# Retiming of the prologue loads, the attention and bias pipeline, and the block-boundary normalisation in the two-layer backbone kernel

A Trainium2 kernel in Tile, reviewed for correctness before it was run.

## The reference

~~~python
import jax, jax.numpy as jnp
from jax import lax
import numpy as np
D_MODEL = 2048
BATCH = 1
SEQ = 256
DEPTH = 2
GRID_W = 64
CTX_LEN = 256
NA_HEADS = 8
HEAD_DIM = 128
NA_WIDTH = NA_HEADS * HEAD_DIM
CONV_CH = D_MODEL - NA_WIDTH
CONV_K = 3
WIN_ROWS = 8
WIN_COLS = 16
EVEN_IN = 3 * NA_WIDTH + 3 * CONV_CH
EVEN_SPLITS = (NA_WIDTH, 2 * NA_WIDTH, 3 * NA_WIDTH, 3 * NA_WIDTH + CONV_CH, 3 * NA_WIDTH + 2 * CONV_CH)
CHUNK = 128
SG_WIDTH = D_MODEL
SG_GROUPS = 16
SG_GROUP_DIM = SG_WIDTH // SG_GROUPS
FFN_HIDDEN = ((8 * D_MODEL // 3 + 255) // 256) * 256
EPS = 1e-6
NEG_INF = -1e30
kernel_name = "hybrid_natten_shortconv_gmlp_dit"
def rmsnorm(x, g):
    xf = x.astype(jnp.float32)
    y = xf * lax.rsqrt(jnp.mean(xf * xf, axis=-1, keepdims=True) + EPS)
    return (y * g.astype(jnp.float32)).astype(x.dtype)
def layernorm(x, g, b):
    xf = x.astype(jnp.float32)
    mu = jnp.mean(xf, axis=-1, keepdims=True)
    var = jnp.mean(jnp.square(xf - mu), axis=-1, keepdims=True)
    y = (xf - mu) * lax.rsqrt(var + EPS)
    return (y * g.astype(jnp.float32) + b.astype(jnp.float32)).astype(x.dtype)
def ada_mods(cond, w, b):
    m = jax.nn.silu(cond) @ w + b
    return jnp.split(m[:, None, :], 6, axis=-1)
def modulate(h, shift, scale):
    return h * (1.0 + scale) + shift
def heads(t):
    b, l, _ = t.shape
    return t.reshape(b, l, NA_HEADS, HEAD_DIM).transpose(0, 2, 1, 3)
def merge_heads(t):
    b, h, l, d = t.shape
    return t.transpose(0, 2, 1, 3).reshape(b, l, h * d)
def neighbourhood_attention(q, k, v, k_ctx, v_ctx, rpb, rows):
    b, h, s, d = q.shape
    kr = min(WIN_ROWS, rows)
    r = jnp.arange(rows)
    row_start = jnp.clip(r - kr // 2, 0, rows - kr)
    row_idx = row_start[:, None] + jnp.arange(kr)[None, :]
    col = jnp.arange(GRID_W)
    col_start = jnp.clip(col - WIN_COLS // 2, 0, GRID_W - WIN_COLS)
    col_mask = (col[None, :] >= col_start[:, None]) & (col[None, :] < col_start[:, None] + WIN_COLS)
    mask = jnp.tile(col_mask, (1, kr))
    qg = q.reshape(b, h, rows, GRID_W, d)
    kg = k.reshape(b, h, rows, GRID_W, d)[:, :, row_idx].reshape(b, h, rows, kr * GRID_W, d)
    vg = v.reshape(b, h, rows, GRID_W, d)[:, :, row_idx].reshape(b, h, rows, kr * GRID_W, d)
    dr = row_idx - r[:, None] + (WIN_ROWS - 1)
    dc = jnp.clip(col[None, :] - col[:, None], -(WIN_COLS - 1), WIN_COLS - 1) + (WIN_COLS - 1)
    bias = rpb[:, dr[:, None, :, None], dc[None, :, None, :]]
    bias = bias.reshape(h, rows, GRID_W, kr * GRID_W).astype(jnp.float32)
    scale = d ** -0.5
    s_loc = jnp.einsum('bhrqd,bhrkd->bhrqk', qg, kg).astype(jnp.float32) * scale + bias
    s_loc = jnp.where(mask, s_loc, NEG_INF)
    s_ctx = jnp.einsum('bhrqd,bhld->bhrql', qg, k_ctx).astype(jnp.float32) * scale
    p = jax.nn.softmax(jnp.concatenate([s_loc, s_ctx], axis=-1), axis=-1).astype(v.dtype)
    p_loc, p_ctx = p[..., :kr * GRID_W], p[..., kr * GRID_W:]
    out = (jnp.einsum('bhrqk,bhrkd->bhrqd', p_loc, vg)
           + jnp.einsum('bhrql,bhld->bhrqd', p_ctx, v_ctx))
    return out.reshape(b, h, s, d)
def context_attention(q, k, v):
    s = jnp.einsum('bhqd,bhkd->bhqk', q, k).astype(jnp.float32) * (q.shape[-1] ** -0.5)
    p = jax.nn.softmax(s, axis=-1).astype(v.dtype)
    return jnp.einsum('bhqk,bhkd->bhqd', p, v)
def short_gated_conv(u, gate_b, gate_c, w_conv):
    z = gate_c * u
    zp = jnp.pad(z, ((0, 0), (1, 1), (0, 0)))
    y = zp[:, :-2] * w_conv[0] + zp[:, 1:-1] * w_conv[1] + zp[:, 2:] * w_conv[2]
    return gate_b * y
def even_mixer(hx, hc, w_in, w_out, rpb, w_conv, rows, ctx_out):
    qx, kx, vx, bx, cx, ux = jnp.split(hx @ w_in, EVEN_SPLITS, axis=-1)
    if ctx_out:
        qc, kc, vc, bc, cc, uc = jnp.split(hc @ w_in, EVEN_SPLITS, axis=-1)
    else:
        kc, vc = jnp.split(hc @ w_in[:, NA_WIDTH:3 * NA_WIDTH], 2, axis=-1)
    kc_h, vc_h = heads(kc), heads(vc)
    attn_x = neighbourhood_attention(heads(qx), heads(kx), heads(vx), kc_h, vc_h, rpb, rows)
    mix_x = jnp.concatenate([merge_heads(attn_x), short_gated_conv(ux, bx, cx, w_conv)], axis=-1) @ w_out
    if not ctx_out:
        return mix_x, None
    attn_c = context_attention(heads(qc), kc_h, vc_h)
    mix_c = jnp.concatenate([merge_heads(attn_c), short_gated_conv(uc, bc, cc, w_conv)], axis=-1) @ w_out
    return mix_x, mix_c
def odd_mixer(h, w_in, w_out, ln_g, ln_b, w_s, b_s):
    z = jax.nn.gelu(h @ w_in)
    u, v = jnp.split(z, 2, axis=-1)
    v = layernorm(v, ln_g, ln_b)
    b, l, _ = v.shape
    n = l // CHUNK
    vg = v.reshape(b, n, CHUNK, SG_GROUPS, SG_GROUP_DIM)
    mixed = jnp.einsum('gts,bnsgc->bntgc', w_s, vg) + b_s.T[None, None, :, :, None]
    return (u * mixed.reshape(b, l, SG_WIDTH)) @ w_out
def swiglu(h, w_gate, w_up, w_down):
    return (jax.nn.silu(h @ w_gate) * (h @ w_up)) @ w_down
def setup_inputs(seed: int = 0) -> dict:
    key = jax.random.key(seed)
    ks = jax.random.split(key, 24)
    n_even = (DEPTH + 1) // 2
    n_odd = DEPTH // 2
    f32 = jnp.float32
    def nrm(k, shape, scale):
        return jax.random.normal(k, shape, f32) * scale
    return {
        "x": nrm(ks[0], (BATCH, SEQ, D_MODEL), 1.0),
        "c": nrm(ks[1], (BATCH, D_MODEL), 1.0),
        "ctx": nrm(ks[2], (BATCH, CTX_LEN, D_MODEL), 1.0),
        "c_ctx": nrm(ks[3], (D_MODEL,), 1.0),
        "ada_w": nrm(ks[4], (DEPTH, D_MODEL, 6 * D_MODEL), 0.5 * D_MODEL ** -0.5),
        "ada_b": nrm(ks[5], (DEPTH, 6 * D_MODEL), 0.02),
        "norm_mix_g": 1.0 + nrm(ks[6], (DEPTH, D_MODEL), 0.02),
        "norm_ffn_g": 1.0 + nrm(ks[7], (DEPTH, D_MODEL), 0.02),
        "ffn_w_gate": nrm(ks[8], (DEPTH, D_MODEL, FFN_HIDDEN), D_MODEL ** -0.5),
        "ffn_w_up": nrm(ks[9], (DEPTH, D_MODEL, FFN_HIDDEN), D_MODEL ** -0.5),
        "ffn_w_down": nrm(ks[10], (DEPTH, FFN_HIDDEN, D_MODEL), FFN_HIDDEN ** -0.5),
        "even_w_in": nrm(ks[11], (n_even, D_MODEL, EVEN_IN), D_MODEL ** -0.5),
        "even_w_out": nrm(ks[12], (n_even, NA_WIDTH + CONV_CH, D_MODEL), (NA_WIDTH + CONV_CH) ** -0.5),
        "rpb": nrm(ks[13], (n_even, NA_HEADS, 2 * WIN_ROWS - 1, 2 * WIN_COLS - 1), 0.1),
        "conv_w": nrm(ks[14], (n_even, CONV_K, CONV_CH), CONV_K ** -0.5),
        "odd_w_in": nrm(ks[15], (n_odd, D_MODEL, 2 * SG_WIDTH), D_MODEL ** -0.5),
        "odd_w_out": nrm(ks[16], (n_odd, SG_WIDTH, D_MODEL), SG_WIDTH ** -0.5),
        "sg_ln_g": 1.0 + nrm(ks[17], (n_odd, SG_WIDTH), 0.02),
        "sg_ln_b": nrm(ks[18], (n_odd, SG_WIDTH), 0.02),
        "sg_w": nrm(ks[19], (n_odd, SG_GROUPS, CHUNK, CHUNK), CHUNK ** -0.5),
        "sg_b": 1.0 + nrm(ks[20], (n_odd, SG_GROUPS, CHUNK), 0.02),
        "final_norm_g": 1.0 + nrm(ks[21], (D_MODEL,), 0.02),
    }
def reference(x, c, ctx, c_ctx, ada_w, ada_b, norm_mix_g, norm_ffn_g, ffn_w_gate, ffn_w_up,
              ffn_w_down, even_w_in, even_w_out, rpb, conv_w, odd_w_in, odd_w_out,
              sg_ln_g, sg_ln_b, sg_w, sg_b, final_norm_g):
    rows = x.shape[1] // GRID_W
    for i in range(DEPTH):
        j = i // 2
        ctx_needed = any(l % 2 == 0 for l in range(i + 1, DEPTH))
        sh_x, sc_x, g_x, shf_x, scf_x, gf_x = ada_mods(c, ada_w[i], ada_b[i])
        sh_c, sc_c, g_c, shf_c, scf_c, gf_c = ada_mods(c_ctx[None], ada_w[i], ada_b[i])
        hx = modulate(rmsnorm(x, norm_mix_g[i]), sh_x, sc_x)
        need_hc = (i % 2 == 0) or ctx_needed
        hc = modulate(rmsnorm(ctx, norm_mix_g[i]), sh_c, sc_c) if need_hc else None
        if i % 2 == 0:
            mix_x, mix_c = even_mixer(hx, hc, even_w_in[j], even_w_out[j], rpb[j], conv_w[j],
                                      rows, ctx_needed)
        else:
            mix_x = odd_mixer(hx, odd_w_in[j], odd_w_out[j], sg_ln_g[j], sg_ln_b[j], sg_w[j], sg_b[j])
            mix_c = (odd_mixer(hc, odd_w_in[j], odd_w_out[j], sg_ln_g[j], sg_ln_b[j], sg_w[j], sg_b[j])
                     if ctx_needed else None)
        x = x + g_x * mix_x
        hx = modulate(rmsnorm(x, norm_ffn_g[i]), shf_x, scf_x)
        x = x + gf_x * swiglu(hx, ffn_w_gate[i], ffn_w_up[i], ffn_w_down[i])
        if ctx_needed:
            ctx = ctx + g_c * mix_c
            hc = modulate(rmsnorm(ctx, norm_ffn_g[i]), shf_c, scf_c)
            ctx = ctx + gf_c * swiglu(hc, ffn_w_gate[i], ffn_w_up[i], ffn_w_down[i])
    return rmsnorm(x, final_norm_g)
_first_inputs = setup_inputs
def setup_inputs(seed=0):
    import zlib
    import numpy as np
    out = dict(_first_inputs(seed))
    spreads = {}
    factors = {'norm_mix_g': 4.555,
     'norm_ffn_g': 22.014,
     'rpb': 64.0,
     'sg_ln_g': 64.0,
     'sg_ln_b': 64.0,
     'sg_b': 64.0,
     'final_norm_g': 7.391}
    for name, (base, spread) in spreads.items():
        noise = np.random.default_rng([zlib.crc32(name.encode()), seed]).standard_normal(out[name].shape)
        drawn = base * np.exp(spread * noise) if base else spread * noise
        out[name] = __import__('jax').numpy.asarray(drawn.astype(out[name].dtype))
    for name, factor in factors.items():
        out[name] = (out[name] * factor).astype(out[name].dtype)
    return out
_narrow_inputs = setup_inputs
def setup_inputs(seed=0):
    out = dict(_narrow_inputs(seed))
    wider = {'sg_ln_g': 6.27, 'sg_ln_b': 6.39, 'sg_b': 6.42, 'final_norm_g': 3.02}
    for name, times in wider.items():
        mean = out[name].mean()
        out[name] = (mean + times * (out[name] - mean)).astype(out[name].dtype)
    return out
_drawn_inputs = setup_inputs
def setup_inputs(seed=0):
    import zlib
    import numpy as np
    out = dict(_drawn_inputs(seed))
    spreads = {}
    factors = {}
    for name, (base, spread) in spreads.items():
        noise = np.random.default_rng([zlib.crc32(name.encode()), seed]).standard_normal(out[name].shape)
        drawn = base * np.exp(spread * noise) if base else spread * noise
        out[name] = __import__('jax').numpy.asarray(drawn.astype(out[name].dtype))
    for name, factor in factors.items():
        out[name] = (out[name] * factor).astype(out[name].dtype)
    return out
~~~

## The kernel before

This version passed the check below.

Parts that the change does not touch are left out, as marked.

~~~python
from contextlib import ExitStack
import concourse.bass as bass
import concourse.tile as tile
from concourse import mybir
from concourse.masks import make_identity
from concourse._compat import with_exitstack
F32 = mybir.dt.float32
F32R = mybir.dt.float32r
AF = mybir.ActivationFunctionType
ALU = mybir.AluOpType
AX = mybir.AxisListType
PSUM = bass.MemoryType.PSUM
P = 128
D = 2048
KT = 16
TOK = 256
HEADS = 8
GRID = 64
ROWS = 4
KR = 4
RPB_R, RPB_C = 15, 31
HID = 5632
HT = HID // P
NB_H = HID // 512
EPS = 1e-6
NEG = -1e30
C_C, C_CTX, C_ADAB, C_GMIX, C_GFFN, C_CONV, C_SGB = 0, 16, 32, 224, 256, 288, 312
NCOL = 328
LAG = 5
TW, TWA = 4, 3
HI_LEAD, DMA_LEAD, LEAD_IN = 8, 13, 14
RATE_SH, RATE_V1, RATE_EARLY, RATE_LATE = 1.5, 1.25, 0.88, 0.6
HOMES = {0: (1, 2, 1, 2), 1: (0, 0, 0, 1), 2: (0, 0, 1, 2)}
LEAD_AT = range(-14, -8), range(-8, -3), range(-3, 0)
X_AT = {0: (0,), 1: (1, 2), 2: (3, 4), 3: (5, 6), 4: (7,)}
FIRST_WAIT, KV_WAIT, X1_WAIT, ROW_WAIT = 2, 3, 4, 6
QUIET, LN_QUIET = (10, 5), (32, 39)
N_SPARE, SPARE_LEAD = 2, 12
NORM_WAIT = 4
def seq(text):
    return [[(a[0], int(a[1])) for a in step.split()] for step in text.split(",")]
NORM_SEQ = seq("T0 T1, E0 E1, T2 T3, E2 E3"), seq("T0, E0 T1, E1 T2, E2 T3, E3")
ACT_N = 1,
ATT_AT = (20, 6), (83, 5)
B_RAW, B_HL, B_ADA, B_STG = 4, 6, 3, 7
@with_exitstack
def tile_backbone(
    ctx: ExitStack,
    tc: tile.TileContext,
    cols: bass.AP,
    xT: bass.AP,
    cT: bass.AP,
    x: bass.AP,
    ada_sc: bass.AP,
    ada_sh: bass.AP,
    ada_rest0: bass.AP,
    ada_rest1: bass.AP,
    c_row: bass.AP,
    w_in: bass.AP,
    w_out0: bass.AP,
    rpb: bass.AP,
    w_gate: bass.AP,
# ... lines 63 to 71 left out
):
    nc = tc.nc
    const = ctx.enter_context(tc.tile_pool(name="const", bufs=1))
    big = ctx.enter_context(tc.tile_pool(name="big", bufs=6))
    rawp = ctx.enter_context(tc.tile_pool(name="rawp", bufs=B_RAW))
    hip = ctx.enter_context(tc.tile_pool(name="hip", bufs=B_HL))
    lop = ctx.enter_context(tc.tile_pool(name="lop", bufs=B_HL))
    adap = ctx.enter_context(tc.tile_pool(name="adap", bufs=B_ADA))
    rowp = ctx.enter_context(tc.tile_pool(name="rowp", bufs=4))
    stg = ctx.enter_context(tc.tile_pool(name="stg", bufs=B_STG))
    tiny = ctx.enter_context(tc.tile_pool(name="tiny", bufs=4))
    scratch = ctx.enter_context(tc.tile_pool(name="scratch", bufs=4, space=bass.MemoryType.DRAM))
    mmp = ctx.enter_context(tc.tile_pool(name="mmp", bufs=4, space=PSUM))
    tpp = ctx.enter_context(tc.tile_pool(name="tpp", bufs=4, space=PSUM))
    def big_f32(name):
        return big.tile([P, 4096], F32, tag="big", name=name)
    def big_r(name):
        return big.tile([P, 4096], F32R, tag="big", name=name).rearrange(
            "p (s k t) -> p s k t", s=2, k=8)
    def stage(name, dt=F32):
        return stg.tile([P, 512], dt, tag="stg", name=name)
    def mm_tile(name):
        return mmp.tile([P, 512], F32, tag="mm", name=name)
    def tp_tile(name):
        return tpp.tile([P, 512], F32, tag="tp", name=name)
    colt = const.tile([P, NCOL], F32, name="colt")
    nc.sync.dma_start(colt, cols)
    ident = const.tile([P, P], F32, name="ident")
    make_identity(nc, ident)
    ones = const.tile([P, P], F32, name="ones")
    nc.vector.memset(ones, 1.0)
    mhalf = const.tile([P, 4], F32, name="mhalf")
    nc.vector.memset(mhalf, -0.5)
    cpad = stage("cpad").rearrange("p (k c) -> p k c", c=32)
    nc.gpsimd.memset(cpad, 0.0)
    s_b = const.tile([P, D], F32, name="s_b")
    sel = const.tile([P, 2], F32, name="sel")
    idv = ident.rearrange("p (g c) -> p g c", c=32)
    nc.vector.tensor_reduce(out=sel, in_=idv[:, :, 0:2].rearrange("p g c -> p c g"),
                            axis=AX.X, op=ALU.add)
    mask = const.tile([P, GRID], F32, name="mask")
    nc.gpsimd.memset(mask, 0.0)
    for half in range(2):
        m = mask[64 * half:64 * half + 64]
        nc.gpsimd.affine_select(out=m[:, 0:48], in_=m[:, 0:48], compare_op=ALU.is_ge, fill=NEG,
                                base=-55, pattern=[[1, 48]], channel_multiplier=1)
        nc.gpsimd.affine_select(out=m[:, 16:64], in_=m[:, 16:64], compare_op=ALU.is_ge, fill=NEG,
                                base=70 - 16, pattern=[[-1, 48]], channel_multiplier=-1)
    nc.scalar.activation(cpad[:, :, 0:1], colt[:, C_C:C_C + 16].unsqueeze(2), AF.Silu)
    nc.scalar.activation(cpad[:, :, 1:2], colt[:, C_CTX:C_CTX + 16].unsqueeze(2), AF.Silu)
    def adab(l, sec, kt=0, n=16):
        o = C_ADAB + 96 * l + 16 * sec + kt
        return colt[:, o:o + n]
    def split(raw):
        n = raw.shape[1]
        hi = hip.tile([P, 1024], F32R, tag="hl0", name="hi")[:, 0:n]
        lo = lop.tile([P, 1024], F32R, tag="hl1", name="lo")[:, 0:n]
        nc.scalar.activation(hi, raw, AF.Copy)
        nc.vector.tensor_tensor(out=lo, in0=raw, in1=hi.bitcast(F32), op=ALU.subtract)
        return [w.rearrange("p (j n) -> p j n", j=2) for w in (hi, lo)]
    def split_tiles(raw):
        n = raw.shape[1]
        return [hip.tile([P, 1024], F32R, tag="hl0", name="hi")[:, 0:n],
                lop.tile([P, 1024], F32R, tag="hl1", name="lo")[:, 0:n]]
    def split_half(raw, parts, j):
        n = raw.shape[1] // 2
        hi, lo = (w[:, n * j:n * j + n] for w in parts)
        nc.scalar.activation(hi, raw[:, n * j:n * j + n], AF.Copy)
        nc.vector.tensor_tensor(out=lo, in0=raw[:, n * j:n * j + n], in1=hi.bitcast(F32), op=ALU.subtract)
    def load_w(src):
        raw = rawp.tile([P, 1024], F32, tag="raw", name="raw")
        nc.sync.dma_start(raw, src)
        return raw
    def mm3(ps, lh, ll, rh, rl, first, last):
        nc.tensor.matmul(ps, lh, rh, start=first, stop=False)
        nc.tensor.matmul(ps, lh, rl, start=False, stop=False)
        nc.tensor.matmul(ps, ll, rh, start=False, stop=last)
    def rstd(dst, ssq, scale):
        n = dst.shape[1]
        v = tiny.tile([P, n], F32, tag="v%d" % n, name="v")
        nc.vector.tensor_scalar(v, ssq, scale, EPS, op0=ALU.mult, op1=ALU.add)
        nc.gpsimd.tensor_tensor(out=dst, in0=v, in1=mhalf[:, 0:n], op=ALU.pow)
    A = {}
    SH = {}
    GROW = {}
    for l in range(2):
        for part in ("mix", "ffn")[1 - l:]:
            A[l, part] = const.tile([P, KT], F32, name="A_%d_%s" % (l, part))
            SH[l, part] = const.tile([P, KT], F32, name="SH_%d_%s" % (l, part))
    def gcol(l, part):
        o = (C_GMIX if part == "mix" else C_GFFN) + 16 * l
        return colt[:, o:o + 16]
    ada_plan = [(0, 2), (0, 3), (0, 4), (0, 5), (1, 0), (1, 1), (1, 2), (1, 3), (1, 4), (1, 5)]
    ada_raw = {}
    ada_acc = {}
    ada = {"loaded": 0, "done": 0, "due": 0.0}
    N_ADA = 32 * len(ada_plan)
    def ada_load():
        m = ada["loaded"]
        if m == N_ADA:
            return
        l, sec = ada_plan[m // 32]
        src = (ada_rest0[sec - 2] if l == 0 else ada_rest1[sec])[m // 2 % 16, m % 2]
        ada_raw[m] = adap.tile([P, 1024], F32, tag="ada", name="adaw")
        nc.sync.dma_start(ada_raw[m], src)
        ada["loaded"] += 1
    def ada_compute():
        m = ada["done"]
        (l, sec), kt, hf = ada_plan[m // 32], m // 2 % 16, m % 2
        if m % 32 == 0:
            ada_acc[m // 32] = tiny.tile([P, 2, KT], F32, tag="acc", name="acc")
# ... lines 183 to 198 left out
    LINE = {}
    t32 = const.tile([P, 32], F32, name="t32")
    nc.vector.memset(t32, 0.0)
    def gate_line(l, sec, acc):
# ... lines 203 to 209 left out
        LINE[l, sec] = scratch.tile([KT, P], F32, tag="line", name="line")
        nc.gpsimd.dma_start(LINE[l, sec], g16)
    def load_rows(l, sec, k=0):
        yield from wait(k)
        for nb in range(4):
            row = rowp.tile([P, 512], F32, tag="row", name="row")
# ... lines 216 to 229 left out
    TX = [big_r("tx0"), big_r("tx1")]
    TC = [big_r("tc0"), big_r("tc1")]
# ... lines 232 to 234 left out
    Am = const.tile([P, KT, 2], F32, name="Am")
    Sm = const.tile([P, KT, 2], F32, name="Sm")
    r4 = const.tile([P, 4], F32, name="r4")
# ... lines 238 to 245 left out
    def load_half(src):
        raw = rawp.tile([P, 1024], F32, tag="raw", name="raw")[:, 0:512]
# ... lines 248 to 285 left out
    def ada_tile(src, home):
        k, n = src.shape[1:]
        pool, tag = ((adap, "ada"), (hip, "hl0"), (lop, "hl1"))[home]
        raw = pool.tile([P, 1024], F32, tag=tag, name="adaw")[:, 0:k * n].rearrange("p (k n) -> p k n", k=k)
# ... lines 290 to 297 left out
    def load_x(s):
        for src, dst in ((xT, xt), (cT, ct)):
            nc.sync.dma_start(dst[:, 2 * s:2 * s + 2], src[:, 2 * s:2 * s + 2])
    def scale_step(s, cps, after=()):
        for jj in range(2):
            kt = 2 * s + jj
# ... lines 304 to 335 left out
    def row_norms(diag):
# ... lines 337 to 340 left out
        return rb
    def shift_step(s, cps, rb):
        for jj in range(2):
            kt = 2 * s + jj
            nc.vector.tensor_scalar(Sm[:, kt], cps[:, 2 * jj:2 * jj + 2], adab(0, 0, kt, 1), None, op0=ALU.add)
        for jj in range(2):
            kt = 2 * s + jj
            for si, T in enumerate((TX, TC)):
# ... lines 349 to 354 left out
                nc.vector.scalar_tensor_tensor(out=tl, in0=f, scalar=sh, in1=th.bitcast(F32),
                                               op0=ALU.add, op1=ALU.subtract)
    def copy(i, dst, src):
        (nc.vector.tensor_copy if i % 2 else nc.scalar.copy)(dst, src)
    KV = [None, None]
    def kT(h):
        return KV[h // 4][:, 512 * (h % 4):512 * (h % 4) + 512]
    def vv(h, i):
        o = 2048 + 512 * i + 128 * (h % 4)
        return KV[h // 4][:, o:o + 128]
    def v_dst(half, i, n0=0, n=512):
        return KV[half][:, 2048 + 512 * i + n0:2048 + 512 * i + n0 + n]
    def k_done(half, ks):
        for f in range(4):
            tp = tp_tile("kt")
# ... lines 370 to 377 left out
    def kv_part(k):
# ... lines 379 to 384 left out
        if k == 31:
            KV[0] = big_f32("kv0")
            ks0.extend(rowp.tile([P, 512], F32, tag="row", name="ks0") for _ in range(4))
# ... lines 388 to 392 left out
    MIX = []
# ... lines 394 to 396 left out
    starts = {}
    def block(srcs, kts, lhs, evac, pre=None):
        ps = {}
        n = len(srcs)
# ... lines 401 to 418 left out
    def transpose4(src512, name):
# ... lines 420 to 422 left out
        return tp
    def hi_part(dst, src):
        nc.scalar.activation(dst, src, AF.Copy)
    def lo_part(dst, src, hi):
        nc.vector.tensor_tensor(out=dst, in0=src, in1=hi.bitcast(F32), op=ALU.subtract)
    def quad(T, kt, t):
# ... lines 429 to 452 left out
    def v1_unit(kc, i, hi, lo):
        if i == 0:
            if kc == 0:
                for nb in (2, 4):
                    rows[nb] = tp_tile("aps")
            for nb, w in zip((2, 4), w24.pop(kc)):
                row_pair(rows[nb], w, kc)
# ... lines 460 to 464 left out
        if kc == 0 and i == 0:
            return k1_done()
        return v1_evac(i) if kc == 7 else None
    def v1_evac(i):
        copy(i, v_dst(1, i), vps[i])
        if i == 0:
# ... lines 471 to 473 left out
            for h in range(2):
                for k in range(2):
                    nc.scalar.activation(selb[0][:, h, k], ones, AF.Copy, scale=sel2[:, h, k:k + 1])
        if i == 3:
            yield
            MIX.extend([big_r("mixa"), big_r("mixb")])
            yield from first_kv()
    for kc in range(8):
        items.append((w_in[5, kc], kc, v1_unit))
    N_V1 = len(items)
    def first_kv():
        yield from wait(FIRST_WAIT)
        for nb, n in ((2, 512), (4, 256)):
            bcs = []
            for si in range(2):
                bc = tp_tile("bc")
                for h in range(2):
                    nc.tensor.matmul(bc[:, n // 2 * h:n // 2 * h + n // 2], selb[0][:, h, si], asbs[nb][:, 0:n // 2],
                                     start=True, stop=True)
                bcs.append(bc)
            yield
            for i in range(4):
                dst = ks0[i] if nb == 2 else v_dst(0, i, 0, n)
                nc.vector.scalar_tensor_tensor(out=dst, in0=dst, scalar=r4[:, i:i + 1], in1=bcs[i // 2][:, 0:n],
                                               op0=ALU.mult, op1=ALU.add)
                if i == 1:
                    yield
            yield from wait(KV_WAIT)
            if nb == 2:
                for f in range(4):
                    tp = tp_tile("kt")
                    for i in range(4):
                        nc.tensor.transpose(tp[:, 128 * i:128 * i + 128], ks0[i][:, 128 * f:128 * f + 128],
                                            ident)
                    yield
                    copy(f, kT(f), tp)
    QT = {}
    BIAS = {}
    def q_block(half):
        def evac(t, ps):
            qs = stage("qs")
            nc.scalar.activation(qs, ps, AF.Copy, scale=P ** -0.5)
            yield from wait(TW)
            tp = transpose4(qs, "qtp")
            yield
            QT[half, t] = stage("qt")
            nc.vector.tensor_copy(QT[half, t].rearrange("p (r c) -> p r c", c=GRID), rev(tp, 8))
        block([w_in[half, kc] for kc in range(8)], list(range(KT)), lhs_T(TX), evac)
    def conv_blocks(half):
        us, z, y = {}, [], []
        def row(name):
            return rowp.tile([P, 2, TOK], F32, tag="row", name=name)
# ... lines 526 to 528 left out
        def evac_c(t, ps):
            if t == 0:
                z.extend([row("z0"), row("z1")])
            nc.vector.tensor_tensor(out=us[t], in0=ps, in1=us[t], op=ALU.mult)
            yield from wait(TW)
            tp = transpose4(us[t], "ztp").rearrange("p (i k t) -> p i k t", i=2, k=2)
# ... lines 535 to 537 left out
            if t == 1:
                y.extend([row("y0"), row("y1")])
                for f in range(4):
                    yield
                    cw = colt[:, C_CONV + 3 * (4 * half + f):C_CONV + 3 * (4 * half + f) + 3]
                    zf, yf = z[f // 2][:, f % 2], y[f // 2][:, f % 2]
                    nc.scalar.activation(yf, zf, AF.Copy, scale=cw[:, 1:2])
                    nc.vector.scalar_tensor_tensor(out=yf[:, 1:TOK], in0=zf[:, 0:TOK - 1], scalar=cw[:, 0:1],
                                                   in1=yf[:, 1:TOK], op0=ALU.mult, op1=ALU.add)
                    nc.vector.scalar_tensor_tensor(out=yf[:, 0:TOK - 1], in0=zf[:, 1:TOK], scalar=cw[:, 2:3],
                                                   in1=yf[:, 0:TOK - 1], op0=ALU.mult, op1=ALU.add)
        def evac_b(t, ps):
            bs = stage("bs")
# ... lines 551 to 555 left out
            for i in range(2):
                yt = y[i][:, :, ts]
                nc.vector.tensor_tensor(out=yt, in0=tp[:, i], in1=yt, op=ALU.mult)
                k0 = 4 * half + 2 * i
                hi_part(MIX[1][:, 0, k0:k0 + 2, ts], yt)
            yield
            for i in range(2):
                k0 = 4 * half + 2 * i
                lo_part(MIX[1][:, 1, k0:k0 + 2, ts], y[i][:, :, ts], MIX[1][:, 0, k0:k0 + 2, ts])
        for nb, evac in ((10 + half, evac_u), (8 + half, evac_c), (6 + half, evac_b)):
            block([w_in[nb, kc] for kc in range(8)], list(range(KT)), lhs_T(TX), evac)
    def bias_tile(h):
        ball = stage("bias")[:, 0:6 * GRID].rearrange("p (m c) -> p m c", c=GRID)
        BIAS[h] = ball
        for r2 in range(2):
            off = h * RPB_R * RPB_C + (5 - r2) * RPB_C - 48
            src = bass.AP(rpb.tensor, rpb.offset + off, [[1, GRID], [RPB_C, 6], [1, GRID]])
            nc.sync.dma_start(ball[64 * r2:64 * r2 + 64], src)
        nc.gpsimd.tensor_tensor(out=ball, in0=ball, in1=mask.unsqueeze(1).to_broadcast([P, 6, GRID]), op=ALU.add)
    def attention(h, t):
        if t == 0:
            bias_tile(h)
            for _ in range(3):
                yield
        bias = BIAS[h][:, 2 - 2 * t:6 - 2 * t]
        sp = tp_tile("s")
        nc.tensor.matmul(sp, QT[h // 4, t][:, 128 * (h % 4):128 * (h % 4) + 128], kT(h), start=True, stop=True)
        yield
        s = stage("s")
        nc.scalar.copy(s[:, 256:512], sp[:, 256:512])
        nc.vector.tensor_tensor(out=s[:, 0:256], in0=sp[:, 0:256], in1=bias.rearrange("p r c -> p (r c)"),
                                op=ALU.add)
        yield
        mx = tiny.tile([P, 1], F32, tag="mx", name="mx")
        nc.vector.tensor_reduce(out=mx, in_=s, axis=AX.X, op=ALU.max, negate=True)
        yield
        sm = tiny.tile([P, 1], F32, tag="sm", name="sm")
        nc.scalar.activation(s, s, AF.Exp, bias=mx, accum_out=sm)
        yield
        rs = tiny.tile([P, 1], F32, tag="rs", name="rs")
        nc.vector.reciprocal(rs, sm)
        nc.vector.tensor_scalar(s, s, rs, None, op0=ALU.mult)
        yield from wait(TWA)
        tp = transpose4(s, "pt")
        yield
        pt = stage("pts")
        copy(h, pt, tp)
        yield from wait(TWA)
        av = tp_tile("av")
        for i in range(4):
            nc.tensor.matmul(av[:, 0:128], vv(h, i), pt[:, 128 * i:128 * i + 128],
                             start=(i == 0), stop=(i == 3))
        yield
        dh, dl = (MIX[0][:, k, h, 128 * t:128 * t + 128].rearrange("p (r c) -> p r c", c=GRID) for k in range(2))
        hi_part(dh, rev(av[:, 0:128], 2))
        yield
        lo_part(dl, rev(av[:, 0:128], 2), dh)
    q_block(0)
    conv_blocks(0)
    q_block(1)
    conv_blocks(1)
    ssqs = {}
    def residual(ps, t, nb, l, sec, key=None):
        assert (l, sec, nb) in GROW
        g = stage("g")
        nc.vector.tensor_tensor(out=g, in0=ps, in1=GROW[l, sec, nb], op=ALU.mult)
        xv = X1[0][:, t, 512 * nb:512 * nb + 512]
        nc.vector.tensor_tensor(out=xv, in0=xv, in1=g, op=ALU.add)
        if key is not None:
            if nb == 0:
                ssqs[key, t] = tiny.tile([P, 4], F32, tag="ssq", name="ssq")
# ... lines 627 to 629 left out
            if nb == 2:
                yield
                nc.vector.tensor_reduce(out=sq[:, 3:4], in_=sq[:, 0:3], axis=AX.X, op=ALU.add)
                nc.vector.tensor_scalar(sq[:, 0:1], sq[:, 3:4], 1.0 / D, EPS, op0=ALU.mult, op1=ALU.add)
    def rms(key, t):
        sq = ssqs[key, t]
        v = tiny.tile([P, 1], F32, tag="v1", name="v")
        nc.vector.scalar_tensor_tensor(out=v, in0=sq[:, 3:4], scalar=1.0 / D, in1=sq[:, 0:1],
                                       op0=ALU.mult, op1=ALU.add)
        r = tiny.tile([P, 1], F32, tag="r", name="r")
        nc.gpsimd.tensor_tensor(out=r, in0=v, in1=mhalf[:, 0:1], op=ALU.pow)
        return r
    def norm_T(key, t, l, part, T):
        assert ada["done"] >= 32 * (1 + max(ada_plan.index((l, sec)) for sec in ((0, 1), (3, 4))[part == "ffn"]))
        r = rms(key, t)
        ns = [stage("n") for _ in range(4)]
        for q in range(4):
            xq = X1[0][:, t, 512 * q:512 * q + 512]
            if q in ACT_N:
                nc.scalar.activation(ns[q], xq, AF.Copy, scale=r)
            else:
                nc.vector.tensor_scalar(ns[q], xq, r, None, op0=ALU.mult)
        for _ in range(NORM_WAIT):
            yield
        tps = {}
        def flip(q):
            tps[q] = [tp_tile("ntp")[:, 0:256] for _ in range(2)]
            for j in range(4):
                nc.tensor.transpose(tps[q][j // 2][:, 128 * (j % 2):128 * (j % 2) + 128],
                                    ns[q][:, 128 * j:128 * j + 128], ident)
        def fill(q):
            h, lw = quad(T, 4 * q, t)
            hs = stage("hs").rearrange("p (i k t) -> p i k t", i=2, k=2)
            for j in (0, 2, 1, 3):
                kt = 4 * q + j
                a, b = A[l, part][:, kt:kt + 1], SH[l, part][:, kt:kt + 1]
                src = tps[q][j // 2][:, 128 * (j % 2):128 * (j % 2) + 128]
                if j < 2:
                    nc.scalar.activation(hs[:, 0, j], src, AF.Identity, bias=b, scale=a)
                else:
                    nc.vector.tensor_scalar(hs[:, 1, j - 2], src, a, b, op0=ALU.mult, op1=ALU.add)
            for k in range(2):
                ks = slice(2 * k, 2 * k + 2)
                hi_part(h[:, ks], hs[:, k])
                lo_part(lw[:, ks], hs[:, k], h[:, ks])
        for step in NORM_SEQ[t]:
            for what, q in step:
                (flip if what == "T" else fill)(q)
            yield
    def load_x1(t):
        yield from wait(X1_WAIT)
        if t == 0:
            X1.append(big_f32("x1").rearrange("p (t n) -> p t n", t=2))
        nc.sync.dma_start(X1[0][:, t], x[128 * t:128 * t + 128])
    for nb in range(4):
        def pre(t, nb=nb):
            if nb == 0:
                go(load_x1(t))
                if t == 0:
                    go(load_rows(0, 2, ROW_WAIT))
        def evac(t, ps, nb=nb):
            yield from residual(ps, t, nb, 0, 2, "f0")
        block([w_out0[nb, kc] for kc in range(8)], list(range(KT)), lhs_T(MIX), evac, pre)
    def ffn(l, next_key):
        T = []
# ... lines 695 to 700 left out
        for gi, (b0, b1) in enumerate(groups):
            hid = {}
            last = gi == len(groups) - 1
            for nb in range(b0, b1):
# ... lines 705 to 708 left out
                def evac_u(t, ps, sg=sg, i=nb - b0, hid=hid):
                    if t == 0 and i % 2 == 0:
                        hid[i // 2] = big_r("hid")
                    h = sg[t]
                    nc.vector.tensor_tensor(out=h, in0=ps, in1=h, op=ALU.mult)
                    yield from wait(TW)
                    tp = transpose4(h, "htp")
# ... lines 716 to 719 left out
            for nb in range(4):
                def evac_d(t, ps, nb=nb, last=last):
                    yield from residual(ps, t, nb, l, 5, next_key if last else None)
                    if last and next_key == "fin" and nb < 3:
                        yield
                        xq = X1[0][:, t, 512 * nb:512 * nb + 512]
                        nc.gpsimd.tensor_tensor(out=xq, in0=xq, in1=fin_row(nb), op=ALU.mult)
                def pre_d(t, first=nb == 0 and gi == 0):
                    if first and t == 0:
# ... lines 729 to 732 left out
    ffn(0, "m1")
    T1 = []
    MIX1 = []
    V1 = []
    LNS = {}
    def start_odd(t):
        if t == 0:
            T1.extend([big_r("tm0"), big_r("tm1")])
        return norm_T("m1", t, 1, "mix", T1)
    boundary(start_odd)
    def layer_norm():
        vec = []
        for t in range(2):
            mv = tiny.tile([P, 2], F32, tag="mv", name="mv")
            nc.vector.bn_aggr(out=mv, in_=LNS[t])
            rv = tiny.tile([P, 1], F32, tag="rv", name="rv")
# ... lines 749 to 751 left out
        def load(q):
            rowsq[q] = []
            for src in (sg_ln_g, sg_ln_b):
                g = stage("lgb")
                nc.sync.dma_start(g, src[512 * q:512 * q + 512].partition_broadcast(P))
                rowsq[q].append(g)
        load(0)
        yield
        yield
        for t in range(2):
            mv, rv = vec[t]
            nb = tiny.tile([P, 1], F32, tag="nmr", name="nmr")
            nc.vector.scalar_tensor_tensor(out=nb, in0=mv[:, 0:1], scalar=-1.0, in1=rv, op0=ALU.mult, op1=ALU.mult)
            vec[t] = (nb, rv)
        for q in range(4):
            if q < 3:
                load(q + 1)
            for t in range(2):
                nb, rv = vec[t]
                vq = V1[0][:, t, 512 * q:512 * q + 512]
                nc.scalar.activation(vq, vq, AF.Identity, bias=nb, scale=rv)
                nc.vector.tensor_tensor(out=vq, in0=vq, in1=rowsq[q][0], op=ALU.mult)
                yield
                nc.vector.tensor_tensor(out=vq, in0=vq, in1=rowsq[q][1], op=ALU.add)
                yield
    for nb in range(4):
        def pre(t, nb=nb):
            if nb == 0:
                if t == 0:
                    V1.append(big_f32("v1").rearrange("p (t n) -> p t n", t=2))
                LNS[t] = tiny.tile([P, 4, 6], F32, tag="lns", name="lns")
        def evac(t, ps, nb=nb):
# ... lines 784 to 787 left out
            if nb == 3 and t == 1:
                yield
                yield from layer_norm()
        block([w_odd_in[4 + nb, kc] for kc in range(8)], list(range(KT)), lhs_T(T1), evac, pre)
    for nb in range(4):
        ws = {}
# ... lines 794 to 799 left out
        def evac(t, ps, nb=nb, ws=ws):
            u = stage("ug")
            nc.scalar.activation(u, ps, AF.Gelu_apprx_tanh)
            sp = tp_tile("sgu")
            for j in range(4):
                g = 4 * nb + j
                js = slice(128 * j, 128 * j + 128)
                nc.tensor.matmul(sp[:, js], ws[0][:, js], V1[0][:, t, 128 * g:128 * g + 128],
                                 start=True, stop=True)
            yield
            for j in range(4):
                g = 4 * nb + j
                js = slice(128 * j, 128 * j + 128)
                nc.vector.scalar_tensor_tensor(out=u[:, js], in0=sp[:, js],
                                               scalar=colt[:, C_SGB + g:C_SGB + g + 1], in1=u[:, js],
                                               op0=ALU.add, op1=ALU.mult)
            yield from wait(TW)
            tp = transpose4(u, "utp")
            yield
            put4(MIX1, 4 * nb, t, tp)
        block([w_odd_in[nb, kc] for kc in range(8)], list(range(KT)), lhs_T(T1), evac, pre)
    for nb in range(4):
        def evac(t, ps, nb=nb):
# ... lines 823 to 827 left out
    FIN = []
    def fin_row(q):
        if not FIN:
            for hf in range(2):
                f = adap.tile([P, 1024], F32, tag="ada", name="fin")
# ... lines 833 to 836 left out
    def final(t):
        r = rms("fin", t)
        for q in (3, 0, 1, 2):
            xq = X1[0][:, t, 512 * q:512 * q + 512]
            if q == 3:
                nc.vector.scalar_tensor_tensor(out=xq, in0=xq, scalar=r, in1=fin_row(q),
                                               op0=ALU.mult, op1=ALU.mult)
            elif q == 2:
                nc.vector.tensor_scalar(xq, xq, r, None, op0=ALU.mult)
            else:
                nc.scalar.activation(xq, xq, AF.Copy, scale=r)
            (nc.scalar if q == 1 else nc.sync).dma_start(out[128 * t:128 * t + 128, 512 * q:512 * q + 512], xq)
        yield
    n = len(items)
    bounds.append(n)
    starts[n] = final
    units = [(i, t) for i in range(N_V1) for t in range(4)]
    lo_i = N_V1
    for b in bounds:
        head = min(lo_i + LAG, b) if lo_i > N_V1 else lo_i
        tail = max(b - LAG, head)
        groups = [list(range(lo_i, head))] + [[i] for i in range(head, tail)] + [list(range(tail, b))]
        for grp in groups:
# ... lines 860 to 871 left out
    for i in range(n):
        lead = SPARE_LEAD if i in spare else HI_LEAD
        p_hi = max(p_hi, first[i] - lead)
        if i not in spare:
            slots = 2 if i < N_V1 else 1
            if len(common) + slots > B_HL:
                p_hi = max(p_hi, last[common[-B_HL + slots - 1]] + 1)
            common.extend([i] * slots)
            if i < N_V1:
                at_row.setdefault(p_hi, []).append(i)
        p_lo = max(p_lo, p_hi + 1 if p_hi < first[i] else p_hi, first[i] - lead + 1)
        pos_lo[i] = p_lo
        p_dma = max(p_dma, first[i] - DMA_LEAD - (lead - HI_LEAD), pos_lo[i - B_RAW] if i >= B_RAW else p_dma)
        at_dma.setdefault(p_dma, []).append(i)
        at_hi.setdefault(p_hi, []).append(i)
        at_lo.setdefault(p_lo, []).append(i)
    spare_tile = {}
    def part_tile(i, k):
        if i not in spare:
            return (hip, lop)[k].tile([P, 1024], F32R, tag="hl%d" % k, name="hl%d" % k)
        b = i - spare[i]
        if b not in spare_tile:
            spare_tile[b] = big.tile([P, 4096], F32R, tag="big", name="spare")
        o = 2048 * spare[i] + 1024 * k
        return spare_tile[b][:, o:o + 1024]
    gens = []
    def go(g):
        if g is not None:
            gens.append(g)
            if next(g, gens) is gens:
                gens.remove(g)
    def advance():
        for g in list(gens):
            if next(g, gens) is gens:
                gens.remove(g)
    att_at = {}
    for half, (u, step) in enumerate(ATT_AT):
        for k in range(8):
            att_at[4 * N_V1 + u + step * k] = (4 * half + k // 2, k % 2)
    quiet = [(b - QUIET[0], b + QUIET[1]) for b in bounds[:-1]]
    quiet.append((bounds[1] + LN_QUIET[0], bounds[1] + LN_QUIET[1]))
    raws, his, los = {}, {}, {}
    def leads(u):
        for k in at_lo.get(u, ()):
            los[k] = part_tile(k, 1)
            lo_part(los[k], raws.pop(k), his[k])
        for k in at_dma.get(u, ()):
            raws[k] = rawp.tile([P, 1024], F32, tag="raw", name="raw")
            nc.sync.dma_start(raws[k], items[k][0])
        for k in at_row.get(u, ()):
            row_load(k)
        for k in at_hi.get(u, ()):
            his[k] = part_tile(k, 0)
            hi_part(his[k], raws[k])
    sel2 = const.tile([P, 2, 2], F32, name="sel2")
    for h in range(2):
        nc.vector.tensor_tensor(out=sel2[:, h], in0=idv[:, h, 0:2], in1=idv[:, 2 + h, 0:2], op=ALU.add)
    acc_ps[0] = [mm_tile("k") for _ in range(4)], half_tiles()
    diag = rb = None
    for g in range(17):
        blk = g < 16
        if blk:
            tiles = [ada_tile((ada_sc if g < 8 else ada_sh)[g % 8, q], HOMES.get(g, HOMES[2])[q]) for q in range(4)]
            for s in X_AT.get(g, ()):
                load_x(s)
            raw = load_w(w_in[2 + g // 8, g % 8]), load_half(half_block(g % 8, 256 * (g // 8)))
        if g == 1:
            kv_part(0)
            kv_part(1)
        if blk:
            aps = tp_tile("aps")
            for q in range(4):
                row_part(aps, tiles[q], 4 * q)
            asb = row_done(aps, 256)
        if g >= 8:
            while ada["loaded"] < min(ada["done"] + 1, 14):
                ada_load()
        if g == 4:
            nc.gpsimd.dma_start(s_b, c_row.partition_broadcast(P))
        if g > 0:
            kv_part(4 * g - (2 if g == 1 else 4))
        if g == 16:
            for u in LEAD_AT[1]:
                leads(u)
        if blk:
            cps = to_cols(asb, 2)
            if g == 0:
                pair = [split_tiles(r) for r in raw]
                held[0] = [[w.rearrange("p (j n) -> p j n", j=2) for w in p] for p in pair]
                scale_step(g, cps, [lambda j=j: [split_half(r, p, j) for r, p in zip(raw, pair)] for j in range(2)])
            elif g < 8:
                scale_step(g, cps)
            else:
                shift_step(g - 8, cps, rb)
            if g > 0:
                held[g] = [split(r) for r in raw]
        if g > 1:
            kv_part(4 * g - 3)
        if g == 6:
            diag = row_sums()
        if g > 1:
            kv_part(4 * g - 2)
        if g > 0:
            kv_part(4 * g - 1)
        if g == 6:
            rb = row_norms(diag)
        for s in X_AT.get(g, ()):
            squares(s)
        if g == 5:
            nc.scalar.activation(s_b, s_b, AF.Silu)
        if 8 <= g < 16:
            ada_ticks(RATE_SH)
        if g == 15:
            for u in LEAD_AT[0]:
                leads(u)
    KV[1] = big_f32("kv1")
    ks1.extend(stage("ks1") for _ in range(4))
    kv_done(*acc_ps[1], ks1, 256)
    for u in LEAD_AT[2]:
        leads(u)
    nc.vector.tensor_copy(cpad[:, :, 0:2], Sm)
    for u in range(len(units)):
        leads(u)
        i, t = units[u]
        _, ci, run = items[i]
        hi, lo = (w.rearrange("p (j n) -> p j n", j=2) for w in (his[i], los[i]))
        advance()
        go(run(ci, t, hi, lo))
        if i + 1 in starts:
            go(starts[i + 1](t))
        if u in att_at:
            go(attention(*att_at[u]))
        if not any(a <= i < b for a, b in quiet):
            ada["due"] += 0.25 * RATE_V1 if i < N_V1 else 0.5 * (RATE_EARLY if i < N_V1 + 96 else RATE_LATE)
            while ada["done"] < min(ada["due"], N_ADA):
                go(ada_compute())
            while ada["loaded"] < min(ada["done"] + B_ADA - 1, N_ADA):
                ada_load()
    while gens:
        advance()
_OUTS = [((TOK, D), "float32")]
def _cols(v):
    n = v.shape[-1] // P
    return v.reshape(-1, n, P).transpose(2, 0, 1).reshape(P, -1)
def _moving(w):
    k, n = w.shape
    return w.reshape(k // 256, 2, P, n // 512, 512).transpose(3, 0, 2, 1, 4).reshape(n // 512, k // 256, P, 1024)
def _columns(w):
    k, n = w.shape
# ... lines 1021 to 1049 left out
def kernel(**inputs):
# ... lines 1051 to 1055 left out
    for name, a in _layout(np, {k: np.asarray(v) for k, v in inputs.items()}):
        a = np.ascontiguousarray(a)
        arrays["in_%s_dram" % name] = a
        args.append(nc.dram_tensor("in_%s_dram" % name, a.shape, mybir.dt.from_np(a.dtype),
                                   kind="ExternalInput").ap())
    for k, (shape, dtype) in enumerate(_OUTS):
        dt = mybir.dt.from_np(np.dtype(dtype))
        args.append(nc.dram_tensor("out_%d_dram" % k, shape, dt, kind="ExternalOutput").ap())
# ... lines 1064 to 1068 left out
~~~

## The change

The edit smooths engine load without changing the arithmetic. Bias tiles are fetched nine units ahead of the attention step that reads them, and the softmax scaling moves from VectorE to ScalarE with a unit of its own. Boundary normalisation transposes each 512-column quarter into one PSUM tile and uses one five-step sequence for both token halves, with `LAG` raised to 6 to match. The x and ada loads in the prologue are spread more evenly, and the tick rates are rebalanced to keep the ada total where it was.

~~~diff
--- before.py
+++ after.py
@@ -25,24 +25,24 @@
 EPS = 1e-6
 NEG = -1e30
 C_C, C_CTX, C_ADAB, C_GMIX, C_GFFN, C_CONV, C_SGB = 0, 16, 32, 224, 256, 288, 312
 NCOL = 328
-LAG = 5
+LAG = 6
 TW, TWA = 4, 3
 HI_LEAD, DMA_LEAD, LEAD_IN = 8, 13, 14
-RATE_SH, RATE_V1, RATE_EARLY, RATE_LATE = 1.5, 1.25, 0.88, 0.6
+RATE_SH, RATE_V1, RATE_EARLY, RATE_LATE = 1, 1.25, 0.93, 0.6
 HOMES = {0: (1, 2, 1, 2), 1: (0, 0, 0, 1), 2: (0, 0, 1, 2)}
 LEAD_AT = range(-14, -8), range(-8, -3), range(-3, 0)
-X_AT = {0: (0,), 1: (1, 2), 2: (3, 4), 3: (5, 6), 4: (7,)}
+X_AT = {0: (0,), 1: (1,), 2: (2, 3), 3: (4,), 4: (5,), 5: (6, 7)}
 FIRST_WAIT, KV_WAIT, X1_WAIT, ROW_WAIT = 2, 3, 4, 6
 QUIET, LN_QUIET = (10, 5), (32, 39)
 N_SPARE, SPARE_LEAD = 2, 12
 NORM_WAIT = 4
 def seq(text):
     return [[(a[0], int(a[1])) for a in step.split()] for step in text.split(",")]
-NORM_SEQ = seq("T0 T1, E0 E1, T2 T3, E2 E3"), seq("T0, E0 T1, E1 T2, E2 T3, E3")
+NORM_SEQ = seq("T0 T1, E0 T2, E1 T3, E2, E3")
 ACT_N = 1,
-ATT_AT = (20, 6), (83, 5)
+ATT_AT, BIAS_LEAD = ((22, 6), (85, 5)), 9
 B_RAW, B_HL, B_ADA, B_STG = 4, 6, 3, 7
 @with_exitstack
 def tile_backbone(
     ctx: ExitStack,
@@ -572,12 +572,8 @@
             src = bass.AP(rpb.tensor, rpb.offset + off, [[1, GRID], [RPB_C, 6], [1, GRID]])
             nc.sync.dma_start(ball[64 * r2:64 * r2 + 64], src)
         nc.gpsimd.tensor_tensor(out=ball, in0=ball, in1=mask.unsqueeze(1).to_broadcast([P, 6, GRID]), op=ALU.add)
     def attention(h, t):
-        if t == 0:
-            bias_tile(h)
-            for _ in range(3):
-                yield
         bias = BIAS[h][:, 2 - 2 * t:6 - 2 * t]
         sp = tp_tile("s")
         nc.tensor.matmul(sp, QT[h // 4, t][:, 128 * (h % 4):128 * (h % 4) + 128], kT(h), start=True, stop=True)
         yield
@@ -593,9 +589,10 @@
         nc.scalar.activation(s, s, AF.Exp, bias=mx, accum_out=sm)
         yield
         rs = tiny.tile([P, 1], F32, tag="rs", name="rs")
         nc.vector.reciprocal(rs, sm)
-        nc.vector.tensor_scalar(s, s, rs, None, op0=ALU.mult)
+        yield
+        nc.scalar.activation(s, s, AF.Copy, scale=rs)
         yield from wait(TWA)
         tp = transpose4(s, "pt")
         yield
         pt = stage("pts")
@@ -652,28 +649,25 @@
         for _ in range(NORM_WAIT):
             yield
         tps = {}
         def flip(q):
-            tps[q] = [tp_tile("ntp")[:, 0:256] for _ in range(2)]
-            for j in range(4):
-                nc.tensor.transpose(tps[q][j // 2][:, 128 * (j % 2):128 * (j % 2) + 128],
-                                    ns[q][:, 128 * j:128 * j + 128], ident)
+            tps[q] = transpose4(ns[q], "ntp")
         def fill(q):
             h, lw = quad(T, 4 * q, t)
             hs = stage("hs").rearrange("p (i k t) -> p i k t", i=2, k=2)
             for j in (0, 2, 1, 3):
                 kt = 4 * q + j
                 a, b = A[l, part][:, kt:kt + 1], SH[l, part][:, kt:kt + 1]
-                src = tps[q][j // 2][:, 128 * (j % 2):128 * (j % 2) + 128]
+                src = tps[q][:, 128 * j:128 * j + 128]
                 if j < 2:
                     nc.scalar.activation(hs[:, 0, j], src, AF.Identity, bias=b, scale=a)
                 else:
                     nc.vector.tensor_scalar(hs[:, 1, j - 2], src, a, b, op0=ALU.mult, op1=ALU.add)
             for k in range(2):
                 ks = slice(2 * k, 2 * k + 2)
                 hi_part(h[:, ks], hs[:, k])
                 lo_part(lw[:, ks], hs[:, k], h[:, ks])
-        for step in NORM_SEQ[t]:
+        for step in NORM_SEQ:
             for what, q in step:
                 (flip if what == "T" else fill)(q)
             yield
     def load_x1(t):
@@ -903,12 +897,14 @@
     def advance():
         for g in list(gens):
             if next(g, gens) is gens:
                 gens.remove(g)
-    att_at = {}
+    att_at, bias_at = {}, {}
     for half, (u, step) in enumerate(ATT_AT):
         for k in range(8):
             att_at[4 * N_V1 + u + step * k] = (4 * half + k // 2, k % 2)
+            if k % 2 == 0:
+                bias_at[4 * N_V1 + u + step * k - BIAS_LEAD] = 4 * half + k // 2
     quiet = [(b - QUIET[0], b + QUIET[1]) for b in bounds[:-1]]
     quiet.append((bounds[1] + LN_QUIET[0], bounds[1] + LN_QUIET[1]))
     raws, his, los = {}, {}, {}
     def leads(u):
@@ -942,55 +938,58 @@
             aps = tp_tile("aps")
             for q in range(4):
                 row_part(aps, tiles[q], 4 * q)
             asb = row_done(aps, 256)
-        if g >= 8:
-            while ada["loaded"] < min(ada["done"] + 1, 14):
-                ada_load()
+        if 8 <= g < 16:
+            ada_load()
         if g == 4:
             nc.gpsimd.dma_start(s_b, c_row.partition_broadcast(P))
         if g > 0:
             kv_part(4 * g - (2 if g == 1 else 4))
         if g == 16:
             for u in LEAD_AT[1]:
                 leads(u)
+            ada_load()
+            ada_load()
         if blk:
             cps = to_cols(asb, 2)
             if g == 0:
                 pair = [split_tiles(r) for r in raw]
                 held[0] = [[w.rearrange("p (j n) -> p j n", j=2) for w in p] for p in pair]
                 scale_step(g, cps, [lambda j=j: [split_half(r, p, j) for r, p in zip(raw, pair)] for j in range(2)])
             elif g < 8:
                 scale_step(g, cps)
-            else:
+            elif g < 15:
                 shift_step(g - 8, cps, rb)
             if g > 0:
                 held[g] = [split(r) for r in raw]
+            if g == 15:
+                shift_step(7, cps, rb)
         if g > 1:
             kv_part(4 * g - 3)
-        if g == 6:
+        if g == 7:
             diag = row_sums()
         if g > 1:
             kv_part(4 * g - 2)
         if g > 0:
             kv_part(4 * g - 1)
-        if g == 6:
+        if g == 7:
             rb = row_norms(diag)
         for s in X_AT.get(g, ()):
             squares(s)
         if g == 5:
             nc.scalar.activation(s_b, s_b, AF.Silu)
         if 8 <= g < 16:
             ada_ticks(RATE_SH)
         if g == 15:
+            nc.vector.tensor_copy(cpad[:, :, 0:2], Sm)
             for u in LEAD_AT[0]:
                 leads(u)
     KV[1] = big_f32("kv1")
     ks1.extend(stage("ks1") for _ in range(4))
     kv_done(*acc_ps[1], ks1, 256)
     for u in LEAD_AT[2]:
         leads(u)
-    nc.vector.tensor_copy(cpad[:, :, 0:2], Sm)
     for u in range(len(units)):
         leads(u)
         i, t = units[u]
         _, ci, run = items[i]
@@ -998,8 +997,10 @@
         advance()
         go(run(ci, t, hi, lo))
         if i + 1 in starts:
             go(starts[i + 1](t))
+        if u in bias_at:
+            bias_tile(bias_at[u])
         if u in att_at:
             go(attention(*att_at[u]))
         if not any(a <= i < b for a, b in quiet):
             ada["due"] += 0.25 * RATE_V1 if i < N_V1 else 0.5 * (RATE_EARLY if i < N_V1 + 96 else RATE_LATE)
~~~

## The check

The check is the build for the chip, then a run in the instruction-level simulator with its race detector on. The run must end, and the outputs must be finite and agree with the reference within bounds. The ways it can end:

A. it passes
B. a data race: two accesses to the same memory (SBUF, PSUM or DRAM) that nothing orders, a PSUM bank conflict among them
C. a semaphore race: a wait that different increments can meet, or an increment or clear that is not ordered with a wait and can change what the wait sees
D. deadlock or hang: instructions wait on each other for ever, whether the build finds the cycle, the simulator stops, or the run times out
E. NaN or inf turns up in an output or on the way
F. wrong values: finite, but they differ from the reference by more than the check allows
G. a read of memory that was never written or still holds another tile's data, or an access out of bounds
H. the build refuses the kernel: no space, an operand or instruction that the hardware rules do not allow, or a check of the builder such as low-precision accumulation
I. the chip stops the program with an error

## The review, before the run

Units below are counted from `4 * N_V1`. Each block of eight items takes 16 units. Where a body is left out, the reading is inferred from its callers.

**Ada counts: safe.** `RATE_SH = 1` gives 8 computes in the prologue, where it was 12. The v1 units add 32 × 0.3125 = 10. The 86 non-quiet items before item 94 add 86 × 0.93 = 79.98. The total is 97.98, so done = 98 against the 96 that the assert in `norm_T` needs. Two loads at `g == 16` leave loaded ahead of done for the main loop.

**Prologue: safe.**
- Every x slice is loaded at or before the `g` whose `scale_step` reads it.
- All `squares` finish at g = 5 and `row_sums` runs at g = 7. `rb` is first used at g = 8.
- `cpad` takes `Sm` after `shift_step(7)` and after the last `row_part`.

**LAG 6 against `B_HL` 6: safe.** With the tail starting at position 0, head item j gets its high part by 7+j and first needs it at 12+j. Later single items also fit.

**norm_T: safe.** ScalarE and VectorE now read one PSUM bank. The Trainium skill's "PSUM — Partial Sum Buffer" calls overlapping access to one bank and quadrant a collision. Automatic same-bank ordering covers it, as it already does for `sp` in `attention`.

**Attention order: safe.** The last head's `lo_part` is at 120+14 = 134, and `w_out0` reads it at 135. QT[1,0] is set at 83 and read at 85. `BIAS[h]` is set before its use.

**Numerics: unchanged.** `activation(s, s, AF.Copy, scale=rs)` is the same multiply.

**The `stg` pool is the doubtful place.** `B_STG` stays 7, but bias tiles now overlap and each `s` lives one unit longer. `attention` started at u now does:
- sp at u and s at u+1;
- the transposes that free s at u+8;
- pts at u+9 and av at u+12.

In the old half 1, one bias tile at a time gave a peak of exactly 7: two QT, two us, one bias and two attention tiles.

In the new half 1 (85, step 5), the first writes on `stg` run s0 86, b5 86, s1 91, pts0 94, us0 94, us1 95, s2 96, b6 96, pts1 99, s3 101. This takes the hidden `evac_u` to use `stage`, as `evac_b` does.

s2 takes pts0's slot after av0, and b6 takes s1's slot after its transposes. pts1 then finds all seven slots held:
- QT10 and QT11 are read until units 115 and 120.
- us0 and us1 are freed by the `ztp` transposes at 114 and 115.
- b5 is freed by s3's add, and s3 comes after pts1 on the same tag.
- b6 is freed by s5's add, later still.
- s2 is freed by its transposes into pt2 at 103.

Only s2 looks close, but `tp` tiles are also first written in code order: sp3 100, av1 102, pt2 103. av1 is `nc.tensor.matmul(av[:, 0:128], vv(h, i), pt[...])`, which reads pts1.

The cycle is therefore: pts1 waits for s2's slot, s2 waits for pt2, pt2 waits behind av1, and av1 waits for pts1. The us and QT releases also sit behind av1 in `tp` order. Reordering other ready work does not break this.

Half 0 (step 6) also reaches eight live tiles, at units 37, 41 and 49. At 37 the extra tile is a bias waiting on a pts whose av can already run, at 41 it is s3 waiting on s2's transposes at 42, and at 49 it is a bias waiting on us0's `ztp` transposes at 50, so it only stalls.

Least trusted: `bias_tile(bias_at[u])` with `BIAS_LEAD` 9 against seven `stg` slots in the second half. The main escape is that us does not live in `stg`.

Chances: A 0.26, B 0.01, C 0.01, D 0.64, E 0.01, F 0.02, G 0.02, H 0.02, I 0.01.

Forecast: D.

## The result

The version deadlocked.

~~~text
DeadlockException: Deadlock detected!
Tile pts_3959 (needed by I-3960, InstTensorCopy from kernel.py::358) is waiting for a slot of tag 'stg' of pool 'stg' (bufs=7); all of that tag's slots are held by bias_3763, bias_3908, qt_3714, qt_3732, s_3898, us_3876, us_3892.
Tile raw_4013 (needed by I-4014, InstDMACopy from kernel.py::916) is waiting for a slot of tag 'raw' (without tag= or offset=, a tile's tag is its name) of pool 'rawp' (bufs=4); all of that tag's slots are held by raw_3883, raw_3918, raw_3956, raw_3982.
If the tiles on a line above must be live at the same time, raise bufs= for their tag or give some of them another tag.
  line 1065, in kernel: with tile.TileContext(nc) as tc:
~~~

## The repair

A later version passed the same check. Against the failing version:

~~~diff
--- before.py
+++ after.py
@@ -35,19 +35,19 @@
 X_AT = {0: (0,), 1: (1,), 2: (2, 3), 3: (4,), 4: (5,), 5: (6, 7)}
 FIRST_WAIT, KV_WAIT, X1_WAIT, ROW_WAIT = 2, 3, 4, 6
 QUIET, LN_QUIET = (10, 5), (32, 39)
 N_SPARE, SPARE_LEAD = 2, 12
 NORM_WAIT = 4
 def seq(text):
     return [[(a[0], int(a[1])) for a in step.split()] for step in text.split(",")]
 NORM_SEQ = seq("T0 T1, E0 T2, E1 T3, E2, E3")
 ACT_N = 1,
-ATT_AT, BIAS_LEAD = ((22, 6), (85, 5)), 9
+ATT_AT, BIAS_LEAD = ((22, 6), (85, 5)), 6
 B_RAW, B_HL, B_ADA, B_STG = 4, 6, 3, 7
 @with_exitstack
 def tile_backbone(
     ctx: ExitStack,
     tc: tile.TileContext,
     cols: bass.AP,
     xT: bass.AP,
     cT: bass.AP,
     x: bass.AP,
~~~

## Why

**The fault.** `ATT_AT, BIAS_LEAD = ((22, 6), (85, 5)), 9` issues each head's bias tile nine units ahead of its attention step, from the seven-slot `stg` pool (`B_STG` is 7). In the second half, the bias for head 6 then comes before a tile that an earlier attention step needs in order to finish.

**Code order.** Units are counted from `4 * N_V1`. Attention step k of the second half starts at 85 + 5k. The yields give s at +1, the transposes at +8, pts at +9 and av at +12. Head 5's bias is issued at 95 − 9 = 86 and head 6's at 105 − 9 = 96. The first writes on `stg` that matter are:

- QT[1,0] at 83 and QT[1,1] at 84;
- bias 5 at 86;
- us at 94 and 95;
- s2 at 96, then bias 6 at 96;
- pts1 at 99;
- s3 at 101.

This matches the message in kind and in number order. The holders are two qt, bias_3763, us_3876, us_3892, s_3898 and bias_3908. The waiter is pts_3959, later in code than all seven.

**Why no holder lets go.**

- The qt tiles are read by score matmuls up to units 115 and 120.
- Each us tile waits for its `ztp` transposes, at 114 and 115.
- Bias 5 waits for the add that writes s3. That is a `stg` tile later than pts1, so it queues behind pts1.
- Bias 6 waits for the adds that write s4 and s5, later still.
- s2 waits for its transposes into the `tp` tile pt2, at 103.

On tag `tp` the order is sp3 at 100, av1 at 102, pt2 at 103. The av1 matmul reads pts1, so pt2 cannot be first written before pts1 exists. The loop is: pts1 needs s2's slot, s2 needs pt2, pt2 stands behind av1, and av1 needs pts1. The score tiles for the qt reads and the `ztp` tiles stand behind av1 on the same tag.

**The repair.** Its only changed line sets `BIAS_LEAD` to 6. Head 6's bias moves to 105 − 6 = 99. Inside a unit, `advance()` comes before `bias_tile(bias_at[u])`, so pts1 is now written first. At that point six tiles are held: two qt, two us, bias 5 and s2. pts1 takes the seventh slot, av1 runs and frees it, and bias 6 takes it over. The next pair repeats this, with head 7's bias at 109 behind pts3 at 109.

This cures the cycle, because the order of first writes no longer contains it. It leaves no slot spare. By this count 6 is the largest lead that works here, since 7 would put bias 6 at 98, ahead of pts1 (not run). Raising `B_STG` is another way that the message suggests; whether SBUF has room for it is not shown (not run).

**What has nothing to do with it.** The repair keeps `LAG = 6`, the new rates, `X_AT`, `NORM_SEQ`, the moved `row_sums` and `cpad` copy, and the ScalarE scaling. The added `yield` moves pts by one unit. Without it pts1 would be at 98, still behind a bias at 96.

**Not settled.** raw_4013 is later in code than pts_3959. Why its four holders stay unread cannot be derived in full from the printed lines. Since the one-line repair passes, it is no separate fault. For head 4, `copy(h, pt, tp)` picks `nc.scalar.copy`. The message prints InstTensorCopy from line 358, the body of `copy`, and nothing shows which instruction name that branch produces.

## On a chip

No harm reaches a chip, because the exception is raised while the kernel is built, at `with tile.TileContext(nc) as tc:`, and no program comes out. The cycle is one of slot allocation under the order of the code. This rests on the tool message and the code.

## The review in hindsight

The review was right in letter and mechanism. The deciding step was to list the first writes on `stg` with unit numbers and ask, for each of the seven holders at pts1, what frees it: "pts1 then finds all seven slots held". The tool's holder list is the same seven tiles.

It did not stop at the count of eight live tiles. It went on to the order on the second pool, "sp3 100, av1 102, pt2 103", which is what turns a stall into a cycle. It used the same test to call the first half's eight live tiles a stall only. The message shows no wait from that half.

Its stated escape, that us might not live in `stg`, is closed by the message, which names us_3876 and us_3892 among the holders. It did not foresee the second line, about `rawp`, which the repair shows to be no separate fault.

## What to carry to other kernels

When a prefetch is moved earlier in a pool shared with the consumers' own temporaries, list the first writes of that tag in code order and count the holders at each one. Where the pool is full, name the instruction that frees each holder and see whether it stands, directly or through the order of a second tag, behind the tile that waits. A lead that fits at one step spacing can close a cycle at a tighter one, so check each spacing the schedule uses.
